# A change to a kernel

A Trainium2 kernel in raw Bass. Each change is traced through the code before it is run; then its result is given, and at the end why.

## The inputs

From the reference program:

~~~python
D_MODEL = 1024
BATCH = 1
SEQ = 1024
DEPTH = 2
DEC_BATCH = 8
DEC_SEQ = 4
PAST_LEN = 256
PAGE_SIZE = 128
N_A_LAYERS = DEPTH // 2
N_B_LAYERS = DEPTH - N_A_LAYERS
D_RNN = D_MODEL
N_RG_BLOCKS = 8
RG_BLOCK = D_RNN // N_RG_BLOCKS
RG_CONV_W = 4
RG_C = 8.0
HEAD_DIM = 64
N_HEADS = D_MODEL // (2 * HEAD_DIM)
D_K = N_HEADS * 2 * HEAD_DIM
D_V = N_HEADS * 2 * HEAD_DIM
ATTN_SCALE = HEAD_DIM ** -0.5
D_FF = 3 * D_MODEL
FFN_CONV_W = 3
N_BUCKETS = 32
MAX_DISTANCE = 128
Q_BLOCK = 128
EPS = 1e-6
NEG_INF = -1e30
kernel_name = 'yoco_rglru_diffattn_step'
~~~

The reference program's inputs, by name, type and shape:

~~~text
x_prompt: float32 [1, 1024, 1024]
x_sample: float32 [8, 4, 1024]
state_rglru_h: float32 [1, 8, 1024]
state_rglru_conv: float32 [1, 8, 3, 1024]
state_ffn_conv: float32 [2, 8, 2, 6144]
cache_k: float32 [20, 128, 8, 2, 64]
cache_v: float32 [20, 128, 8, 128]
page_table: int32 [8, 2]
rel_bias: float32 [32, 8]
norm_mix: float32 [2, 1024]
norm_ffn: float32 [2, 1024]
final_norm: float32 [1024]
rg_w_in: float32 [1, 1024, 2048]
rg_conv_w: float32 [1, 4, 1024]
rg_conv_b: float32 [1, 1024]
rg_w_a: float32 [1, 8, 128, 128]
rg_b_a: float32 [1, 1024]
rg_w_x: float32 [1, 8, 128, 128]
rg_b_x: float32 [1, 1024]
rg_lambda: float32 [1, 1024]
rg_w_out: float32 [1, 1024, 1024]
kv_norm: float32 [1024]
w_kv: float32 [1024, 2048]
attn_w_q: float32 [1, 1024, 1024]
lam_q1: float32 [1, 64]
lam_k1: float32 [1, 64]
lam_q2: float32 [1, 64]
lam_k2: float32 [1, 64]
attn_subln: float32 [1, 128]
attn_w_o: float32 [1, 1024, 1024]
ffn_w_up: float32 [2, 1024, 6144]
ffn_conv_w: float32 [2, 3, 6144]
ffn_conv_b: float32 [2, 6144]
ffn_w_down: float32 [2, 3072, 1024]
~~~

## The kernel

This version passes the check below. Parts that the changes do not touch are left out, as marked.

~~~python
from contextlib import ExitStack
import numpy as np
import concourse.bass as bass
from concourse import mybir
P = 128
D = 1024
KT = D // P
SEQ = 1024
NB, NS = 8, 4
TS = NB * NS
T = SEQ + TS
NCH = 3
# ... lines 13 to 17 left out
NH = 8
# ... lines 19 to 56 left out
    return 2 * n + 3 if n < 6 else n + 8
def accs_after():
    out = [0] * (2 * KT)
    for n in range(KT):
        out[unit_rec(n)] = acc_rec(n) + 1
        out[unit_gate(n)] = acc_gate(n) + 1
    out += [A_OUT + o + 1 for o in range(KT)]
    def ffn(a):
        r = [up_acc(a, 0, j) + 1 for j in range(4)]
        for g in range(GROUPS):
            if g + 1 < GROUPS:
                r += [up_acc(a, g + 1, j) + 1 for j in range(4)]
            r += [down_acc(a, g, 3) + 1, down_acc(a, g, 7) + 1]
        return r
    out += ffn(A_F0)
    out += [A_A + 1, A_A + 2] + [None] * (3 * NH - 2)
    out += [A_O + o + 1 for o in range(KT)]
    return out + ffn(A_F1)
AFTER = accs_after()
assert len(AFTER) == NU
C_GMIX0, C_GFFN0, C_GKV, C_GMIX1, C_GFFN1, C_GOUT = (8 * i for i in range(6))
C_RGW = 48
C_RGB = C_RGW + RW * KT
C_BA = C_RGB + KT
C_BX = C_BA + KT
C_LAM = C_BX + KT
C_SUB = C_LAM + KT
C_FW = C_SUB + 1
NFC = (FW + 1) * 2 * FT
NCOL = C_FW + 2 * NFC
REL0 = SEQ - 1
LINE = SEQ + P
SROWS = 2 * TS
NKEY = PAST + NS
SCOLS = TS + PAST
TILES = (0, 7, 1, 6, 2, 5, 3, 4)
STEPS = NH * 8
LEAD = 16
RATE = 9
PRODUCTS = (3 * NH - 2) * NCH * KT
def tile_of(g):
    return TILES[g % 8]
def halves(g):
    return tile_of(g) // 4 + 1
def filled(g):
    return min(LEAD + RATE * (g + 1), PRODUCTS)
def chunks_by(g, more):
    return min(LEAD + RATE * g + more, PRODUCTS) // KT
def ring_order():
# ... lines 106 to 122 stand in the diff
def program(nc, I, O, S):
    F32, F32R, I32 = mybir.dt.float32, mybir.dt.float32r, mybir.dt.int32
    ALU, ACT = mybir.AluOpType, mybir.ActivationFunctionType
    X_AXIS = mybir.AxisListType.X
    with ExitStack() as ctx:
        top = [(nc.sbuf_base + 63) // 64 * 64]
        def at(name, shape, dt, offset):
            assert offset + 4 * int(np.prod(shape[1:])) <= nc.sbuf_usable_end, name
            return nc.alloc_sbuf_tensor_at(name, shape, dt, offset=offset)
        def sb(name, shape, dt=F32):
            t = at(name, shape, dt, top[0])
            top[0] += (4 * int(np.prod(shape[1:])) + 31) // 32 * 32
            return t
        b0 = top[0]
        X = sb("x", [P, KT, T])
        a0 = top[0]
        Y = sb("y", [P, KT, T])
        n0 = top[0]
        XNH = sb("xn_hi", [P, KT, T], F32R)
        XNL = sb("xn_lo", [P, KT, T], F32R)
        n1 = top[0]
        w0 = top[0]
        WRAW = sb("w_raw", [P, 2, KT, P])
        WHI = sb("w_hi", [P, 2, KT, P], F32R)
        WLO = sb("w_lo", [P, 2, KT, P], F32R)
        w1 = top[0]
        COL = sb("columns", [P, NCOL])
        ONES = sb("ones", [P, P])
        IDENT = sb("ident", [P, P])
        EPSC = sb("eps", [P, 1])
        CARRY = sb("carriers", [P, 11])
        HBA = sb("half_b_a", [P, KT])
        HBX = sb("half_b_x", [P, KT])
        SP2 = sb("softplus_twice", [P, KT])
        SPM = sb("softplus_minus_4", [P, KT])
        SPT = sb("softplus_tmp", [P, 4, KT])
        NLAM = sb("neg_lambda", [P, 4])
        SUBG = sb("subln_scaled", [P, 1])
        CROW = sb("sample_row_factor", [P, 1])
        T8 = sb("tmp8", [P, NB])
        RST = sb("rg_conv_state", [P, KT, NB, RW - 1])
        H0 = sb("rg_h_state", [P, KT, NB])
        RTAIL = sb("rg_conv_tails", [P, KT, NB + 1, RW - 1])
        HTAIL = sb("rg_h_tails", [P, KT, NB + 1])
        r0 = top[0]
        RINV = sb("inverse_rms", [P, T])
        l0 = top[0]
        LINEW = 1088
        Z = [sb(f"line{i}", [P, LINEW]) for i in range(7)]
# ... lines 172 to 199 left out
        for p, place in enumerate((xr, yr)):
            for name, hi, lo in (("q", QHI, QLO), ("k", KHI, KLO)):
                hi.append(place(f"{name}_high{p}", [P, SEQ], F32R))
                lo.append(place(f"{name}_low{p}", [P, SEQ], F32R))
# ... lines 204 to 217 left out
        SMK = cr("sample_mask", [SROWS, TS])
        QP = cr("q_padded", [P, NB * (SROWS + 1)])
        QD = cr("q_dense", [P, SROWS])
        KS = cr("k_sample", [P, TS])
        VS = cr("v_sample", [TS, P])
        OQ = fr("o_q", [P, 2, 8, P])
        OSM = fr("o_sample", [P, NH, TS])
        OSQ = fr("o_sample_sq", [P, NH, TS])
        SW = fr("sample_w_t", [P, NPG, TS])
        SWN = fr("sample_w_new_t", [TS, TS])
        SC1 = fr("sample_c1", [P, NPG, TS])
        SCN = fr("sample_c1_new", [TS, TS])
# ... lines 230 to 234 left out
        PS = ctx.enter_context(nc.psum_tensor("psum", [P, 8, 512], F32))
# ... lines 236 to 266 left out
        ev_done, ev_free = sem("ev_done"), [sem("ev_free0"), sem("ev_free1")]
# ... lines 268 to 276 left out
        osm_done, sosq_done, sostd_done, son_done, osh_done, osl_done = (
            sem(n) for n in ("osm_done", "sosq_done", "sostd_done", "son_done", "osh_done", "osl_done"))
# ... lines 279 to 306 left out
        def bank(e):
            return 6 + EV[e] % 2
        def wait_event(eng, *e):
            eng.wait_ge(ev_done, EV[e] + 1)
        def wait_event_read(eng, *e):
            eng.wait_ge(ev_free[EV[e] % 2], EV[e] // 2 + 1)
# ... lines 313 to 330 left out
        def _(sp):
# ... lines 332 to 357 left out
            def sample_bias(h):
                for r in range(2 * NS):
                    off = REL0 - PAST - r % NS
                    sp.dma_start(SBI[r * NB:(r + 1) * NB, TS:SCOLS + NS],
# ... lines 362 to 385 left out
            for h in range(NH):
# ... lines 387 to 389 left out
                if h + 1 < NH:
                    wait_event(sp, "scores", h)
                    key_pages(h + 1)
                    wait_event_read(sp, "scores", h)
# ... lines 394 to 422 left out
        def _(pool):
            pool.memset(ONES[:, :], 1.0).then_inc(pool_const, 1)
            pool.memset(EPSC[:, :], EPS).then_inc(pool_const, 1)
            pool.memset(IDENT[:, :], 0.0).then_inc(pool_const, 1)
            pool.wait_ge(pool_const, 3)
            pool.affine_select(out=IDENT[:, :], in_=IDENT[:, :], compare_op=ALU.not_equal, fill=1.0,
# ... lines 429 to 476 left out
            for r in range(2 * NS):
                pool.wait_ge(mask_done, r + 1)
                pool.affine_select(out=SMK[:, :].rearrange("p (b s) -> p b s", b=NB),
                                   in_=SMK[:, :].rearrange("p (b s) -> p b s", b=NB),
                                   compare_op=ALU.not_equal, fill=0.0, base=-NB * r,
# ... lines 482 to 525 left out
        def _(pe):
# ... lines 527 to 544 left out
            def norm_sum(r):
                pe.wait_ge(sum_done, KT * (r + 1))
                pe.matmul(PS[:, 6, :], ONES[:, :], Z[2][:, 0:512], start=True, stop=True)
                pe.matmul(PS[:, 7, :], ONES[:, :], Z[2][:, 512:SEQ], start=True, stop=True
                          ).then_inc(sum_mm, 1)
                pe.wait_ge(root_done, 2 * r + 1)
                pe.matmul(PS[:, 6, 0:TS], ONES[:, :], Z[2][:, SEQ:T], start=True, stop=True
# ... lines 552 to 635 left out
            def fill(n):
                for j in range(pos[0], min(pos[0] + n, PRODUCTS)):
                    q, k = divmod(j, KT)
                    m, c = divmod(q, NCH)
                    if j == 0:
                        wait_read(pe, A_A)
                    if q >= 2 and k == 0:
                        pe.wait_ge(raw_done, q - 1)
                    if c == 0 and k == 0:
                        pe.wait_ge(w_lo, U_A + 2 + m + 1)
                    s, cols = (U_A + m) % 2, slice(c * CH, (c + 1) * CH)
                    pe.matmul(PS[:, q % 2, 0:CH], WHI[:, s, k, :], XNH[:, k, cols],
                              start=(k == 0), stop=False)
                    pe.matmul(PS[:, q % 2, 0:CH], WLO[:, s, k, :], XNH[:, k, cols],
                              start=False, stop=False)
                    last = pe.matmul(PS[:, q % 2, 0:CH], WHI[:, s, k, :], XNL[:, k, cols],
                                     start=False, stop=(k == KT - 1))
                    if k == KT - 1:
                        last.then_inc(chunk_done, 1)
                pos[0] = min(pos[0] + n, PRODUCTS)
            def open_event(*e):
                if EV[e] >= 2:
                    pe.wait_ge(ev_free[EV[e] % 2], EV[e] // 2)
                return bank(e)
            def scores(g):
                h, t = divmod(g, 8)
                i, p = tile_of(g), h % 2
                n = (i + 1) * P
                if t == 0:
                    pe.wait_ge(qkl_done, 2 * h + 2)
                if g:
                    pe.wait_ge(ttr_done, 2 * g)
                for b in range(0, n, 512):
                    w = min(512, n - b)
                    for j, (q, k) in enumerate(((QHI, KHI), (QLO, KHI), (QHI, KLO))):
                        for c in range(2):
                            rows = slice(c * HD, (c + 1) * HD)
                            last = pe.matmul(PS[:, 2 + 2 * c + b // 512, 0:w],
                                             q[p][rows, i * P:(i + 1) * P], k[p][rows, b:b + w],
                                             start=(j == 0), stop=(j == 2))
                            if j == 2 and b + w == n:
                                last.then_inc(s_done, 1)
            def turn_weights(g):
                pe.wait_ge(wc_done, g + 1)
                for half in range(halves(g)):
                    z = open_event("w", g, half)
                    for b in range(4 * half, min(4 * half + 4, tile_of(g) + 1)):
                        last = pe.transpose(PS[:, z, (b % 4) * P:(b % 4 + 1) * P],
                                            PR0[g % 4][:, b * P:(b + 1) * P], IDENT[:, :])
                    last.then_inc(ev_done, 1)
            def values(g):
                i, p = tile_of(g), g // 8 % 2
                wait_weights_read(pe, g)
                if g % 8 == 0:
                    wait_event_read(pe, "v", g // 8, 1)
                z = open_event("o", g)
                for b in range(i + 1):
                    last = pe.matmul(PS[:, z, 0:P], WTS[g % 2][:, b * P:(b + 1) * P], V[p][:, b, :],
                                     start=(b == 0), stop=(b == i))
                last.then_inc(ev_done, 1)
            def turn_values(h):
                n = 3 * h + 2
                wait_raw(pe, n)
                for half in range(2):
                    z = open_event("v", h, half)
                    for b in range(4):
                        j = 4 * half + b
                        last = pe.transpose(PS[:, z, b * P:(b + 1) * P],
                                            RAW[n % 2][:, j * P:(j + 1) * P], IDENT[:, :])
                    last.then_inc(ev_done, 1)
                z = open_event("v", h, 2)
                pe.transpose(PS[0:TS, z, 0:P], RAW[n % 2][:, SEQ:T], IDENT[:, :]).then_inc(ev_done, 1)
            def sample_scores(h):
                pe.wait_ge(kc_in, 256 * (h + 1))
                pe.wait_ge(qs_done, h + 1)
                pe.wait_ge(ks_done, h + 1)
                z = open_event("scores", h)
                pe.matmul(PS[0:SROWS, z, 0:TS], QD[:, :], KS[:, :], start=True, stop=True)
                for b in range(NB):
                    last = pe.matmul(PS[0:SROWS, z, TS:SCOLS], QP[:, b * SROWS:(b + 1) * SROWS],
                                     KC[:, NPG * b:NPG * (b + 1), :].rearrange("p g s -> p (g s)"),
                                     start=(b == 0), stop=(b == NB - 1))
                last.then_inc(ev_done, 1)
            def sample_weights(h):
                pe.wait_ge(spn_done, h + 1)
                z = open_event("weights", h)
                pe.transpose(PS[0:TS, z, 0:SROWS], SPR[:, 0:TS], IDENT[0:SROWS, 0:SROWS])
                for g in range(NPG):
                    last = pe.transpose(PS[:, z, (g + 1) * SROWS:(g + 2) * SROWS],
                                        SPR[:, TS + g * P:TS + (g + 1) * P],
                                        IDENT[0:SROWS, 0:SROWS])
                last.then_inc(ev_done, 1)
            def sample_output(h):
                pe.wait_ge(vc_in, 256 * (h + 1))
                pe.wait_ge(sw_done, 2 * h + 2)
                wait_event_read(pe, "v", h, 2)
                z = open_event("output", h)
                pe.matmul(PS[:, z, 0:TS], VS[:, :], SWN[:, :].rearrange("p (s b) -> p b s", s=NS),
                          start=True, stop=False)
                for b in range(NB):
                    for g in range(NPG):
                        last = pe.matmul(PS[:, z, NS * b:NS * (b + 1)], VC[:, NPG * b + g, :],
                                         SW[:, g, b:TS:NB], start=False,
                                         stop=(b == NB - 1 and g == NPG - 1))
                last.then_inc(ev_done, 1)
            def turn_output(h, half):
                pe.wait_ge(on_done, h + 1)
                z = open_event("ot", h, half)
                for b in range(4):
                    last = pe.transpose(PS[:, z, b * P:(b + 1) * P], OQ[:, h % 2, 4 * half + b, :],
                                        IDENT[:, :])
                last.then_inc(ev_done, 1)
            def project(ks):
                for k in ks:
                    pe.wait_ge(nlo_done, 4 * KT + k + 1)
                    for j in range(2):
                        if k == 0:
                            pe.wait_ge(w_lo, U_O + j + 1)
                        last = product(j, k, A_O + j, XNH[:, k, :], XNL[:, k, :], k == 0, k == KT - 1)
                        if k == KT - 1:
                            last.then_inc(acc_done, 1)
# ... lines 757 to 792 stand in the diff
            turn_output(NH - 1, 0)
            turn_output(NH - 1, 1)
            project((NH - 1,))
            for s in range(2, KT):
                unit(U_O + s, A_O + s, release=(s == KT - 1))
            wait_event_read(pe, "ot", NH - 1, 0)
            wait_event_read(pe, "ot", NH - 1, 1)
            ffn(1, U_F1, A_F1, 5 * KT, 3)
            wait_read(pe, A_F1 + F_ACCS - 1)
            norm_sum(4)
        @block.scalar
        def _(act):
            step = Steps(act, act_step)
            def square(r, k):
                if k >= 2:
                    act.wait_ge(sum_done, KT * r + k - 1)
                act.activation(Z[k % 2][:, 0:T], X[:, k, :], ACT.Square).then_inc(sq_done, 1)
            def high(gain, k):
                act.activation(XNH[:, k, :], X[:, k, :], ACT.Copy, scale=col(gain + k)
                               ).then_inc(nhi_done, 1)
            def root(r):
                act.wait_ge(sum_mm, 2 * r + 1)
                act.activation(RINV[:, 0:SEQ].rearrange("p (b t) -> p b t", b=2), PS[:, 6:8, :],
                               ACT.Sqrt, bias=EPSC[:, :], scale=1.0 / D).then_inc(root_done, 1)
                act.wait_ge(sum_mm, 2 * r + 2)
                act.activation(RINV[:, SEQ:T], PS[:, 6, 0:TS], ACT.Sqrt, bias=EPSC[:, :],
                               scale=1.0 / D).then_inc(root_done, 1)
            def norm_after_units(r, a0, gain, released):
                for k in range(KT - 1):
                    wait_read(act, a0 + k)
                    square(r, k)
                for k in range(KT - 1):
                    act.wait_ge(xn_free, KT - 1 + released + k + 1)
                    high(gain, k)
                wait_read(act, a0 + KT - 1)
                high(gain, KT - 1)
                square(r, KT - 1)
                root(r)
            act.dma_start(LAMV[:, :, :], I["lam"]).then_inc(lam_in, 16)
            for k in range(KT):
                act.dma_start(X[:, k, :], I["x"][:, k, :]).then_inc(x_in[k], 16)
            act.dma_start(TAB[0:BUCKETS, :], I["rel_bias"]).then_inc(tab_in, 16)
            act.dma_start(HOT[:, :], I["one_hot"]).then_inc(tab_in, 16)
            act.dma_start(RST[:, :, :, :], I["rg_conv_state"]).then_inc(rst_in, 16)
            act.dma_start(H0[:, :, :], I["rg_h_state"]).then_inc(rst_in, 16)
            act.dma_start(FST[:, :, :, :], I["ffn_state"][0]).then_inc(fst_in, 16)
            act.wait_ge(pool_const, 4)
            def bias_line():
                act.wait_ge(line_mm, 1)
                act.activation(BLN[:, 0:SEQ].rearrange("h (c n) -> h c n", c=2), PS[0:NH, 6:8, :],
                               ACT.Copy, scale=-1.0).then_inc(line_read, 1)
# ... lines 844 to 853 left out
            act.activation(SPT[:, 1], SPT[:, 0], ACT.Exp, scale=-1.0).then_inc(act_const, 1)
# ... lines 855 to 860 left out
            def tap(n):
# ... lines 862 to 867 left out
                act.activation(Z[6][:, 0:m], Z[4][:, 0:m], ACT.Identity, scale=col(C_RGW + n),
                               bias=col(C_RGB + n)).then_inc(rec_tap, 1)
# ... lines 870 to 878 left out
            def recurrence(n):
# ... lines 880 to 882 left out
                act.activation(as_acc(Z[6][:, 0:T]), acc(acc_diag(n)), ACT.Tanh, scale=0.5,
                               bias=HBA[:, n:n + 1]).then_inc(acc_free[acc_diag(n) % 2], 1)
                wait_acc(act, acc_diag(n) + 1)
                act.wait_ge(h_done, n + 1)
                act.activation(as_acc(Z[1][:, 0:T]), acc(acc_diag(n) + 1), ACT.Tanh, scale=0.5,
                               bias=HBX[:, n:n + 1]).then_inc(acc_free[(acc_diag(n) + 1) % 2], 1)
                wait_read(act, acc_diag(n))
                act.activation(Z[2][:, 0:T], Z[6][:, 0:T], ACT.Tanh, scale=SP2[:, n:n + 1],
                               bias=SP2[:, n:n + 1]).then_inc(s_ready, 1)
                act.activation(Z[3][:, 0:T], Z[6][:, 0:T], ACT.Exp, scale=SPM[:, n:n + 1],
                               bias=SPM[:, n:n + 1])
                act.wait_ge(s_ready, n + 1)
                act.activation(Z[2][:, 0:T], Z[2][:, 0:T], ACT.Sqrt).then_inc(sqrt_ready, 1)
# ... lines 896 to 920 left out
            def ffn(l, a0):
                q = FS[l]
                TMP = (Z[6], Z[3])
                def up(g, i=None):
                    for t in range(2):
                        f = 2 * g + t
                        for v in range(2):
# ... lines 928 to 944 left out
                            act.activation(TMP[v][:, 0:m], Z[4 + v][:, 0:m], ACT.Identity,
                                           scale=w0, bias=wb).then_inc(q["tap_done"], 1)
# ... lines 947 to 981 left out
            def sample_queries(h):
                if h == 0:
                    act.wait_ge(q_zero, 2)
                else:
                    wait_event(act, "scores", h - 1)
                for c in range(2):
                    q = slice(c * HD, (c + 1) * HD)
                    new = RAW[3 * h % 2][q, SEQ:T].rearrange("p (b s) -> p b s", b=NB)
                    act.activation(QP[q, :].rearrange("p (b x) -> p b x", x=SROWS + 1)[
                        :, :, c * TS:(c + 1) * TS:NB], new, ACT.Copy)
                    last = act.activation(QD[q, c * TS:(c + 1) * TS].rearrange(
                        "p (s b) -> p b s", s=NS), new, ACT.Copy)
                last.then_inc(qs_done, 1)
            def keys_out(h):
                n = 3 * h + 1
                act.dma_start(O["k"][:, h, :], RAW[n % 2][:, :]).then_inc(kv_out[n % 2], 16)
                if h:
                    wait_event(act, "scores", h - 1)
                act.activation(KS[:, :], RAW[n % 2][:, SEQ:T], ACT.Copy).then_inc(ks_done, 1)
            def values_out(h):
                n = 3 * h + 2
                wait_raw(act, n)
                act.dma_start(O["v"][:, h, :], RAW[n % 2][:, :]).then_inc(kv_out[n % 2], 16)
                for half in range(2):
                    wait_event(act, "v", h, half)
                    act.activation(V[h % 2][:, 4 * half:4 * half + 4, :].rearrange("p t e -> p (t e)"),
                                   PS[:, bank(("v", h, half)), :], ACT.Copy
                                   ).then_inc(ev_free[EV["v", h, half] % 2], 1)
                wait_event(act, "v", h, 2)
                if h:
                    wait_event(act, "output", h - 1)
                act.activation(VS[:, :], PS[0:TS, bank(("v", h, 2)), 0:P], ACT.Copy
                               ).then_inc(ev_free[EV["v", h, 2] % 2], 1)
            def weights_back(g):
                if g >= 2:
                    wait_event(act, "o", g - 2)
                n = (tile_of(g) + 1) * P
                for half in range(halves(g)):
                    e = ("w", g, half)
                    wait_event(act, *e)
                    lo, hi = 512 * half, min(n, 512 * half + 512)
                    act.activation(WTS[g % 2][:, lo:hi], PS[:, bank(e), 0:hi - lo], ACT.Copy
                                   ).then_inc(ev_free[EV[e] % 2], 1)
            def exponentials(g):
                h, i = g // 8, tile_of(g)
                for c in range(2):
                    act.wait_ge(ttr_done, 2 * g + c + 1)
                    pr = PR[c][g % (4 - 2 * c)][:, 0:(i + 1) * P]
                    act.activation(pr, pr, ACT.Exp, scale=-1.0, bias=MX[:, g % 4, c:c + 1],
                                   accum_out=SSUM[:, h % 2, c, i:i + 1]).then_inc(e_done, 1)
            def square_sum(g):
                h, i = g // 8, tile_of(g)
                wait_event_read(act, "o", g)
                if g:
                    act.wait_ge(osq_done, g)
                act.activation(JUNK[:, :], OQ[:, h % 2, i, :], ACT.Square,
                               accum_out=SQS[:, h % 2, i:i + 1]).then_inc(osq_done, 1)
            def deviation(h):
                act.wait_ge(var_done, h + 1)
                act.activation(SM[:, 2], SM[:, 1], ACT.Sqrt, scale=1.0 / P).then_inc(std_done, 1)
            def output_back(h, half):
                e = ("ot", h, half)
                if h and half == 0:
                    act.wait_ge(o_out, 16 * h)
                wait_event(act, *e)
                act.activation(OTB[:, 512 * half:512 * (half + 1)], PS[:, bank(e), :], ACT.Copy,
                               scale=SUBG[:, :]).then_inc(ev_free[EV[e] % 2], 1)
                if half == 1:
                    wait_event_read(act, "ot", h, 0)
                    wait_event_read(act, "ot", h, 1)
                    act.dma_start(S["o"][:, h, :], OTB[:, :]).then_inc(o_out, 16)
            def sample_exponentials(h):
                wait_event_read(act, "scores", h)
                act.activation(SPR[:, :], SPR[:, :], ACT.Exp, scale=-1.0, bias=SST[:, 0:1],
                               accum_out=SST[:, 1:2]).then_inc(sexp_done, 1)
            def sample_second(h):
                e = ("weights", h)
                wait_event(act, *e)
                if h:
                    act.wait_ge(sw_done, 2 * h)
                act.activation(SC1[:, :, :], PS[:, bank(e), SROWS:3 * SROWS].rearrange(
                    "p (g r) -> p g r", g=NPG)[:, :, TS:SROWS], ACT.Copy).then_inc(sc1_done, 1)
                act.activation(SCN[:, :], PS[0:TS, bank(e), TS:SROWS], ACT.Copy).then_inc(sc1_done, 1)
            def high_o(h):
                act.wait_ge(o_back[h], 16)
                act.activation(XNH[:, h, 0:SEQ], XNL[:, h, 0:SEQ].bitcast(F32), ACT.Copy
                               ).then_inc(nhi_done, 1)
            high_qk(0)
            sample_queries(0)
            high_qk(1)
# ... lines 1072 to 1093 stand in the diff
                    sample_queries(h + 1)
                if t == 6 and h + 1 < NH:
                    high_qk(3 * h + 4)
# ... lines 1097 to 1118 stand in the diff
                e = ("ot", NH - 1, half)
                wait_event(act, *e)
                act.activation(XNH[:, NH - 1, 512 * half:512 * (half + 1)], PS[:, bank(e), :], ACT.Copy,
                               scale=SUBG[:, :]).then_inc(nhi_done if half else osh_done, 1)
            act.dma_start(FST[:, :, :, :], I["ffn_state"][1]).then_inc(fst_in, 16)
            norm_after_units(3, A_O, C_GFFN1, KT - 1)
            act.wait_ge(fst_in, 32)
            ffn(1, A_F1)
            for k in range(KT):
                wait_read(act, down_acc(A_F1, GROUPS - 1, k))
                square(4, k)
            root(4)
        @block.vector
        def _(dve):
            step = Steps(dve, dve_step)
            MUL, ADD, SUB = ALU.mult, ALU.add, ALU.subtract
            def conv_first(src, tmp, taps, bias, hist):
                n = SEQ + NB * (hist + NS)
                if bias is not None:
                    step(dve.tensor_scalar(tmp[:, 0:n], src[:, 0:n], taps[0], bias, MUL, ADD))
                for j in range(1, hist):
                    step(dve.scalar_tensor_tensor(tmp[:, 0:n], src[:, j:j + n], taps[j],
                                                  tmp[:, 0:n], MUL, ADD))
            def conv_last(src, tmp, dst, taps, hist, signal):
                dve.scalar_tensor_tensor(dst[:, 0:SEQ], src[:, hist:hist + SEQ], taps[hist],
                                         tmp[:, 0:SEQ], MUL, ADD)
                dve.scalar_tensor_tensor(dst[:, SEQ:T].rearrange("p (b s) -> p b s", b=NB),
                                         samples(src, hist)[:, :, hist:hist + NS], taps[hist],
                                         samples(tmp, hist)[:, :, 0:NS], MUL, ADD
                                         ).then_inc(signal, 1)
            def evac_line(a, line, hist, i=None, m=0):
                wait_acc(dve, a, i, m)
                b = 3 * (a % 2)
                c2, left = 2 * CH, SEQ - 2 * CH
                dve.tensor_tensor(line[:, hist:hist + c2].rearrange("p (c t) -> p c t", c=2),
                                  PS[:, b:b + 2, 0:CH],
                                  RINV[:, 0:c2].rearrange("p (c t) -> p c t", c=2), MUL)
                dve.tensor_tensor(line[:, hist + c2:hist + SEQ], PS[:, b + 2, 0:left],
                                  RINV[:, c2:SEQ], MUL)
                dve.tensor_tensor(samples(line, hist)[:, :, hist:hist + NS],
                                  PS[:, b + 2, left:CH].rearrange("p (b s) -> p b s", b=NB),
                                  RINV[:, SEQ:T].rearrange("p (b s) -> p b s", b=NB), MUL
                                  ).then_inc(acc_free[a % 2], 1)
            def evac(a, line, i=None, m=0):
                wait_acc(dve, a, i, m)
                dve.tensor_tensor(as_acc(line), acc(a), as_acc(RINV[:, :]), MUL
                                  ).then_inc(acc_free[a % 2], 1)
            def add_square(r, k):
                dve.wait_ge(sq_done, KT * r + k + 1)
# ... lines 1168 to 1412 left out
            def evac_chunks(upto):
                for q in range(taken[0], upto):
                    m, c = divmod(q, NCH)
                    n = m + 2
                    cols = slice(c * CH, (c + 1) * CH)
                    if c == 0:
                        line_free(n)
                    dve.wait_ge(chunk_done, q + 1)
                    if n % 3 == 0:
                        dve.scalar_tensor_tensor(RAW[n % 2][:, cols], PS[:, q % 2, 0:CH], -HD ** -0.5,
                                                 RINV[:, cols], MUL, MUL).then_inc(raw_done, 1)
                    else:
                        dve.tensor_tensor(RAW[n % 2][:, cols], PS[:, q % 2, 0:CH], RINV[:, cols], MUL
                                          ).then_inc(raw_done, 1)
                taken[0] = max(taken[0], upto)
            def output_rows(g):
                h, i = g // 8, tile_of(g)
                wait_event(dve, "o", g)
                if g >= 16 and g % 8 == 0:
                    wait_event(dve, "ot", h - 2, 1)
                e = EV["o", g]
                dve.tensor_copy(OQ[:, h % 2, i, :], PS[:, 6 + e % 2, 0:P]).then_inc(ev_free[e % 2], 1)
# ... lines 1435 to 1462 left out
            def variance(h):
                dve.wait_ge(osq_done, 8 * (h + 1))
                s0 = SSUM[:, h % 2, 0, :]
                if h:
                    dve.wait_ge(std_done, h)
                step(dve.tensor_tensor(SM[:, 1], s0, s0, MUL))
                dve.scalar_tensor_tensor(SM[:, 1], SM[:, 1], P * EPS, SQS[:, h % 2, :], MUL, ADD
                                         ).then_inc(var_done, 1)
            def scaled(h):
                dve.wait_ge(std_done, h + 1)
                step(dve.reciprocal(SM[:, 2], SM[:, 2]))
                dve.tensor_tensor(OQ[:, h % 2, :, :], OQ[:, h % 2, :, :],
                                  SM[:, 2].unsqueeze(2).to_broadcast([P, 8, P]), MUL
                                  ).then_inc(on_done, 1)
            def sample_biases(h):
                dve.wait_ge(sb_in, 128 * (h + 1))
                dve.wait_ge(mask_done, 2 * NS + 1)
                dve.tensor_tensor(SBI[:, 0:TS].rearrange("p (b s) -> p b s", b=NB),
                                  SBI[:, SCOLS:SCOLS + NS].unsqueeze(1).to_broadcast([SROWS, NB, NS]),
                                  SMK[:, :].rearrange("p (b s) -> p b s", b=NB), ADD
                                  ).then_inc(sb_ready, 1)
            def sample_biased(h):
                e = EV["scores", h]
                wait_event(dve, "scores", h)
                if h:
                    wait_event(dve, "weights", h - 1)
                dve.wait_ge(sb_ready, h + 1)
                dve.memset(CARRY[:, 3:4], 0.0)
                dve.tensor_tensor_reduce(SPR[:, :], PS[0:SROWS, 6 + e % 2, 0:SCOLS], SBI[:, 0:SCOLS],
                                         1.0, 3e38, ADD, ALU.min, SST[:, 0:1]
                                         ).then_inc(ev_free[e % 2], 1)
            def sample_normalized(h):
                dve.wait_ge(sexp_done, h + 1)
                step(dve.reciprocal(SST[:, 2:3], SST[:, 1:2]))
                dve.tensor_scalar(SPR[:, :], SPR[:, :], SST[:, 2:3], CROW[0:SROWS, :], MUL, MUL
                                  ).then_inc(spn_done, 1)
            def sample_combined(h):
                e = EV["weights", h]
                z = 6 + e % 2
                dve.wait_ge(sc1_done, 2 * h + 2)
                if h:
                    wait_event(dve, "output", h - 1)
                dve.tensor_tensor(SWN[:, :], PS[0:TS, z, 0:TS], SCN[:, :], ADD).then_inc(sw_done, 1)
                dve.tensor_tensor(SW[:, :, :], PS[:, z, SROWS:3 * SROWS].rearrange(
                    "p (g r) -> p g r", g=NPG)[:, :, 0:TS], SC1[:, :, :], ADD).then_inc(sw_done, 1)
                dve.wait_ge(sw_done, 2 * h + 2)
                dve.memset(CARRY[:, 4:5], 0.0).then_inc(ev_free[e % 2], 1)
            def sample_rows(h):
                e = EV["output", h]
                wait_event(dve, "output", h)
                dve.tensor_copy(OSM[:, h, :], PS[:, 6 + e % 2, 0:TS]).then_inc(ev_free[e % 2], 1)
            def low_o(h):
                dve.wait_ge(nhi_done, 4 * KT + h + 1)
                dve.tensor_tensor(XNL[:, h, 0:SEQ], XNL[:, h, 0:SEQ].bitcast(F32),
# ... lines 1517 to 1549 stand in the diff
            step(dve.reciprocal(OSQ[:, :, :], OSQ[:, :, :]))
            dve.tensor_tensor(OSM[:, :, :], OSM[:, :, :], OSQ[:, :, :], MUL).then_inc(son_done, 1)
            dve.wait_ge(osh_done, 1)
            dve.scalar_tensor_tensor(XNL[:, :, SEQ:T], OSM[:, :, :], SUBG[:, :],
                                     XNH[:, :, SEQ:T].bitcast(F32), MUL, SUB).then_inc(osl_done, 1)
            low_o(NH - 2)
            output_rows(STEPS - 2)
            output_rows(STEPS - 1)
            variance(NH - 1)
            scaled(NH - 1)
            for half in range(2):
                e = EV["ot", NH - 1, half]
                cols = slice(512 * half, 512 * (half + 1))
                dve.wait_ge(*((nhi_done, 4 * KT + NH) if half else (osh_done, 2)))
                dve.scalar_tensor_tensor(XNL[:, NH - 1, cols], PS[:, 6 + e % 2, :], SUBG[:, :],
                                         XNH[:, NH - 1, cols].bitcast(F32), MUL, SUB
                                         ).then_inc(ev_free[e % 2], 1)
            dve.wait_ge(ev_free[EV["ot", NH - 1, 0] % 2], EV["ot", NH - 1, 0] // 2 + 1)
            dve.wait_ge(ev_free[EV["ot", NH - 1, 1] % 2], EV["ot", NH - 1, 1] // 2 + 1)
            dve.memset(CARRY[:, 6:7], 0.0).then_inc(nlo_done, 1)
            dve.wait_ge(x_back, 16)
            norm_after_units(3, A_O, 5, C_GFFN1)
            ffn(1, A_F1)
            for k in range(KT):
                add_to_x(down_acc(A_F1, GROUPS - 1, k), k)
                add_square(4, k)
            inverse(4)
            for k in range(KT):
                dve.scalar_tensor_tensor(Y[:, k, :], X[:, k, :], col(C_GOUT + k), RINV[:, :],
                                         MUL, MUL).then_inc(yt_done, 1)
_OUTPUTS = {
    "y": (P, KT, T), "rg_h": (P, KT, NB + 1), "rg_conv": (P, KT, NB + 1, RW - 1),
    "ffn_conv": (2, P, 2 * FT, NB + 1, FW - 1), "k": (P, KT, T), "v": (P, KT, T),
}
def _tiles(a, rest=()):
    a = np.asarray(a)
    return a.reshape(a.shape[0] // P, P, *a.shape[1:]).swapaxes(0, 1)
def _weight_units(w):
    k, n = w.shape
    return w.reshape(k // P, P, n // P, P).transpose(2, 1, 0, 3)
def _ffn_units(up, down):
    u = _weight_units(up)
    d = down.reshape(GROUPS, 2, P, 2, 4, P).transpose(0, 3, 2, 4, 1, 5).reshape(GROUPS, 2, P, KT, P)
    ups = [np.stack([u[f], u[FT + f]]) for f in range(FT)]
    parts = [ups[0], ups[1]]
    for g in range(GROUPS):
        if g + 1 < GROUPS:
            parts += [ups[2 * g + 2], ups[2 * g + 3]]
        parts.append(d[g])
# ... lines 1599 to 1610 left out
def kernel(x_prompt, x_sample, state_rglru_h, state_rglru_conv, state_ffn_conv, cache_k, cache_v,
# ... lines 1612 to 1618 left out
    x = np.concatenate([f["x_prompt"].reshape(SEQ, D), f["x_sample"].reshape(TS, D)])
# ... lines 1620 to 1677 left out
~~~

## The check

Each version is built for the chip and then run in the instruction-level simulator with its race detector on. The run must end, and the outputs must be finite and agree with the reference within bounds. A version can fail by a data race, a semaphore race, a deadlock, NaN or inf, wrong values, a read of memory that it has not written, or a refusal by the build. The simulator fills memory that was never written with NaN and refuses most reads of bytes that still belong to an earlier tile.

## Change 1, to the kernel above

~~~diff
--- before.py
+++ after.py
@@ -106,17 +106,17 @@
     order = []
     for g in range(STEPS + 3):
         h, t = divmod(g, 8)
+        if g >= 3:
+            order.append(("o", g - 3))
         if 2 <= g < STEPS + 2:
             order += [("w", g - 2, b) for b in range(halves(g - 2))]
-        if g < STEPS and t == 2:
+        if g < STEPS and t == 1:
             order += [("v", h, 0), ("v", h, 1), ("v", h, 2)]
-        if g < STEPS and t in (1, 3, 5):
+        if g < STEPS and t in (0, 2, 4):
             order.append((("scores", "weights", "output")[t // 2], h))
-        if g >= 3:
-            order.append(("o", g - 3))
-        if g < STEPS and h and t >= 6:
-            order.append(("ot", h - 1, t - 6))
-        if g == STEPS:
+        if g < STEPS and h and t in (5, 6):
+            order.append(("ot", h - 1, t - 5))
+        if g == STEPS - 2:
             order.append(("squares",))
     return order + [("ot", NH - 1, 0), ("ot", NH - 1, 1)]
 EV = {e: n for n, e in enumerate(ring_order())}
@@ -757,36 +757,36 @@
             fill(LEAD)
             for g in range(STEPS):
                 h, t = divmod(g, 8)
-                scores(g)
-                fill(RATE // 3)
+                if g >= 3:
+                    values(g - 3)
                 if g >= 2:
                     turn_weights(g - 2)
+                scores(g)
+                fill(RATE)
+                if t == 0:
+                    sample_scores(h)
+                if t == 1:
+                    turn_values(h)
                 if t == 2:
-                    turn_values(h)
-                fill(RATE // 3)
-                if t == 1:
-                    sample_scores(h)
-                if t == 3:
                     sample_weights(h)
-                if t == 5:
+                if t == 4:
                     sample_output(h)
-                if g >= 3:
-                    values(g - 3)
-                fill(RATE - 2 * (RATE // 3))
-                if h and t >= 6:
-                    turn_output(h - 1, t - 6)
+                if h and t in (5, 6):
+                    turn_output(h - 1, t - 5)
+                if g == STEPS - 2:
+                    pe.wait_ge(sosq_done, 1)
+                    z = open_event("squares")
+                    pe.matmul(PS[:, z, 0:NH * TS], ONES[:, :],
+                              OSQ[:, :, :].rearrange("p h t -> p (h t)"),
+                              start=True, stop=True).then_inc(ev_done, 1)
+            values(STEPS - 3)
             turn_weights(STEPS - 2)
-            values(STEPS - 3)
-            pe.wait_ge(sosq_done, 1)
-            z = open_event("squares")
-            pe.matmul(PS[:, z, 0:NH * TS], ONES[:, :], OSQ[:, :, :].rearrange("p h t -> p (h t)"),
-                      start=True, stop=True).then_inc(ev_done, 1)
-            turn_weights(STEPS - 1)
             pe.wait_ge(raw_done, PRODUCTS // KT)
             pe.wait_ge(ttr_done, 2 * STEPS)
             pe.wait_ge(osl_done, 1)
             project(range(0, 2))
             values(STEPS - 2)
+            turn_weights(STEPS - 1)
             project(range(2, 4))
             values(STEPS - 1)
             project(range(4, NH - 1))
@@ -1072,22 +1072,25 @@
             keys_out(0)
             for g in range(STEPS):
                 h, t = divmod(g, 8)
-                if h and t == 7:
-                    output_back(h - 1, 0)
-                if h > 1 and t == 0:
-                    output_back(h - 2, 1)
-                if t == 4:
+                if h and t >= 6:
+                    output_back(h - 1, t - 6)
+                if g == STEPS - 1:
+                    wait_event(act, "squares")
+                    act.activation(OSQ[:, :, :].rearrange("p h t -> p (h t)"),
+                                   PS[:, bank(("squares",)), 0:NH * TS], ACT.Sqrt, scale=1.0 / P,
+                                   bias=EPSC[:, :]).then_inc(ev_free[EV["squares",] % 2], 1)
+                if t == 3:
                     sample_second(h)
+                if t == 2:
+                    values_out(h)
                 if g >= 2:
                     weights_back(g - 2)
-                if t == 2:
-                    values_out(h)
                 exponentials(g)
-                if t == 2:
+                if t == 1:
                     sample_exponentials(h)
-                if g >= 4:
-                    square_sum(g - 4)
-                if h and t == 4:
+                if g >= 3:
+                    square_sum(g - 3)
+                if h and t == 3:
                     deviation(h - 1)
                 if t == 4 and h + 1 < NH:
                     high_qk(3 * h + 3)
@@ -1097,22 +1100,17 @@
                     keys_out(h + 1)
                 if g >= STEPS - 6:
                     high_o(g - (STEPS - 6))
-                if g == STEPS - 2:
+                if g == STEPS - 3:
                     act.wait_ge(osm_done, 1)
                     act.activation(OSQ[:, :, :], OSM[:, :, :], ACT.Square).then_inc(sosq_done, 1)
-            output_back(NH - 2, 1)
             weights_back(STEPS - 2)
-            square_sum(STEPS - 4)
-            wait_event(act, "squares")
-            act.activation(OSQ[:, :, :].rearrange("p h t -> p (h t)"),
-                           PS[:, bank(("squares",)), 0:NH * TS], ACT.Sqrt,
-                           scale=1.0 / P, bias=EPSC[:, :]).then_inc(ev_free[EV["squares",] % 2], 1)
-            weights_back(STEPS - 1)
             act.wait_ge(son_done, 1)
             act.activation(XNH[:, :, SEQ:T], OSM[:, :, :], ACT.Copy, scale=SUBG[:, :]
                            ).then_inc(osh_done, 1)
             high_o(NH - 2)
-            for g in range(STEPS - 3, STEPS):
+            square_sum(STEPS - 3)
+            weights_back(STEPS - 1)
+            for g in range(STEPS - 2, STEPS):
                 square_sum(g)
             deviation(NH - 1)
             for half in range(2):
@@ -1517,33 +1515,32 @@
                                   XNH[:, h, 0:SEQ].bitcast(F32), SUB).then_inc(nlo_done, 1)
             for g in range(STEPS):
                 h, t = divmod(g, 8)
-                if g >= 4:
-                    output_rows(g - 4)
-                if t == 2:
+                if t == 1:
                     sample_biased(h)
-                if t == 4:
+                if t == 3:
                     sample_combined(h)
-                if t == 6:
+                if t == 5:
                     sample_rows(h)
+                if g >= 3:
+                    output_rows(g - 3)
                 biased(g)
-                evac_chunks(chunks_by(g, RATE // 3))
+                evac_chunks(chunks_by(g, 0))
                 if g:
                     combine(g - 1)
-                if t == 1:
+                if t == 0:
                     sample_biases(h)
-                if t == 3:
+                if t == 2:
                     sample_normalized(h)
+                if h and t == 3:
+                    variance(h - 1)
                 if h and t == 4:
-                    variance(h - 1)
-                if h and t == 5:
                     scaled(h - 1)
-                if g == STEPS - 2:
+                if g == STEPS - 3:
                     wait_event_read(dve, "output", NH - 1)
                     dve.memset(CARRY[:, 5:6], 0.0).then_inc(osm_done, 1)
-                evac_chunks(chunks_by(g, 2 * (RATE // 3)))
+                evac_chunks(chunks_by(g, RATE // 2 + 1))
                 if g >= STEPS - 6:
                     low_o(g - (STEPS - 6))
-            output_rows(STEPS - 4)
             combine(STEPS - 1)
             output_rows(STEPS - 3)
             wait_event_read(dve, "squares")
~~~

### Trace

Step 1. The hunks, in order.
- `ring_order`: `("o", g-3)` goes first in a step, before `w`; `v` moves from t=2 to t=1, scores/weights/output to t=0/2/4, `ot` to t=5/6, and `squares` to g=62. This changes EV numbers, banks 6/7 and the `ev_free` thresholds.
- PE: `values(g-3)`, `turn_weights(g-2)`, `scores(g)`, one `fill(RATE)`, then the head events; new tail.
- ACT: `output_back` at t=6/7, the squares root at g=63, `sample_second` at t=3, `values_out` before `weights_back`, `sample_exponentials` at t=1, `square_sum(g-3)`, `deviation` at t=3.
- ACT tail: `sosq_done` at g=61; high parts before `square_sum(61)` and `weights_back(63)`.
- DVE: sample work and `output_rows(g-3)` one step earlier, evacuations at `chunks_by(g,0)` and `chunks_by(g,5)`, variance/scaled at t=3/4, `osm_done` at g=61.

Step 2. Does PE open events in ring order? At g=0 the ring has scores; at g=1 v0, v1, v2; at g=2 w(0,0) and weights. PE issues `sample_scores(0)`, `turn_values(0)`, `turn_weights(0)`, `sample_weights(0)`. At g=62: o(59), w(60), ot(6,1), squares in both. After the loop the ring gives o(61), w(62), o(62), w(63,0), w(63,1), o(63), ot(7,0), ot(7,1). PE gives `values(61)`, `turn_weights(62)`, `values(62)`, `turn_weights(63)`, `values(63)`, `turn_output` twice. The orders are equal, so each `ev_done` count waited for means the right event.

Step 3. `open_event` waits for the event two back. t=0 and t=1: scores(h) precedes o, w0. w0 needs scores freed by `sample_biased(h)`, which DVE runs at t=1 before `output_rows` and `biased(g)`. It needs `sb_ready` h+1 from t=0. A second half w1 needs o(g-3) freed, by DVE `output_rows(g-3)`, also ahead of `biased(g)`. No loop through `scores(g)`.

Step 4. v2 needs v0 freed. That happens in ACT `values_out(h)`, in ACT's step t=2, while PE still stands in step t=1. Can ACT get there? Its step 1 needs `ttr_done` for scores(8h+1), which PE issued before `turn_values`; `sample_exponentials` needs scores read, done; `square_sum(g-3)` needs o(g-3) read, done. In step 2 nothing precedes `values_out`, and it frees v0 and v1 before asking for v2. Had `weights_back(g-2)` stayed first, it would have waited for a w event behind v2; the moved line breaks that cycle.

Step 5. `turn_values(h)` needs RAW of n=3h+2, so 9h+3 chunks. DVE at t=1 takes (16+72h+9+5)//8 = 9h+3. PE has min(72h+34, 528) products issued, and 72h+24 suffice. DVE's way there is `sample_biased(h)`, `output_rows(g-3)`, `biased`, evacuation and `combine(g-1)`, all fed earlier.

Step 6. Can `fill(9)` stall? At g it starts at most chunk (24+9g)//8, needing `raw_done` (16+9g)//8. The first evacuation supplies exactly `chunks_by(g,0)` = (16+9g)//8, from products of earlier steps. First trip: chunk 3 needs 2, supplied 2. g=20: chunk 25 needs 24, supplied 24. Last fill, g=56: (16+504)//8=65 supplied, chunk 65 needs 64. The equality is tight but it holds.

Step 7. RAW reuse. Chunk 9h+6 overwrites the value row of head h; (21+9t)//8 reaches 7 at t=4, after `values_out` at t=2. Chunk 9h+9 comes at t=7 and needs the readers of RAW(3h+3), whose `high_qk` is at t=4. Its six chunks, 9h+6, exist by t=3. `high_qk(3h+4)` at t=6 needs 9h+9 = (21+54)//8 more than 9h, supplied in the same DVE step. The body of `line_free` is left out.

Step 8. t=2 and t=3. Weights need `spn_done`; `sample_normalized` at t=2 follows the t=1 exponentials and `scores(g)`. At t=3 w0 needs weights freed: ACT `sample_second` precedes `weights_back`, and DVE `sample_combined` precedes `output_rows`. DVE reads that bank only after `sc1_done` 2h+2, so ACT and DVE do not collide in it (the Trainium skill's PSUM page makes such a collision an error).

Step 9. t=4 to t=7. Output is freed by `sample_rows` at t=5, ahead of w0's need. `square_sum(8h-1)` runs at ACT t=2, `variance(h-1)` at DVE t=3, `deviation` at ACT t=3, `scaled` at DVE t=4, then `turn_output` at PE t=5. ot0 and ot1 are freed at the head of ACT t=6 and t=7, before `weights_back`. Is OQ overwritten early? Head h+1's first `output_rows` falls at 8(h+1)+3 and waits for ot(h-1,1).

Step 10. Other buffers. WTS[g%2] is written in step g after event o(g-4), issued by PE at g-1. PR0[g%4] is last read by `turn_weights(g-4)` at PE step g-2, before `scores(g)`; matmuls complete in order. V[h%2] is written after event v(h), later than all reads of head h-2. VS waits for output h-1, SPR for weights h-1, and SC1 for `sw_done`.

Step 11. Squares. `sample_rows(7)` runs at g=61, `osm_done` in that step, ACT squares OSM at g=61, and PE waits `sosq_done` at g=62. The squares event is freed by ACT at g=63 before `weights_back(61)`, whose w0 needs it; o(60) needs ot(6,1), freed just before. DVE takes the reciprocal after `wait_event_read(dve, "squares")`.

Step 12. Tail. PE waits `osl_done` after w(62). ACT: `weights_back(62)`, `son_done`, `osh_done`. DVE: `combine(63)`, `output_rows(61)`, reciprocal, `son_done`, `osl_done`. None needs PE beyond w(62). w(63,1) needs o(62) freed, by DVE after `low_o(6)`, which needs `high_o(6)`, now before ACT's `weights_back(63)`. So that closes too. o(63) needs w(63,0), freed by ACT before it asks for w(63,1). `square_sum`, `output_rows` and `weights_back` each cover every g once.

Step 13. Early start: event 0 uses bank 6 without an `ev_free` wait at g=0. `qs_done` comes from ACT after its earlier norm read of bank 6; v0 in bank 7 waits `raw_done`, whose products need RINV. Keys, sample bias and mask are needed one step earlier. In the shown SP lines `key_pages(h+1)` waits only for scores h; the weight-load waits around it and Pool's order are left out.

Step 14. Weighing: no race, wrong count or cycle is found in the printed lines. The riskiest new access is v2 opening at t=1 while its freer sits in ACT's next step; `values_out(h)` placed before `weights_back(g - 2)` closes it. The remaining risk is in unseen SP and Pool waits. The forecast is a pass.

Verdict before the run: it passes the check (chance of passing: 83 in 100).

### Result

The version passed the check. It also gave the right result on a Trainium2 chip.

## Why change 1 passed

A near version deadlocked:

~~~text
DeadlockException: Deadlock detected!
simulate(): machine quiescent with 52 timeline(s) still parked — deadlock:
  core 0 I-13990: parked on SemWait { wait: SyncWait { sync_type: semaphore, id: 185, ant_name: Some("ev_free1"), wait_mode: sem_ge_imm, wait_value: Some(107), wait_reg: None }, receive_overhead_ns: 29 }
  core 0 I-140
~~~

From that version to this one:

~~~diff
--- before.py
+++ after.py
@@ -1075,4 +1075,9 @@
                 if h and t >= 6:
                     output_back(h - 1, t - 6)
+                if g == STEPS - 1:
+                    wait_event(act, "squares")
+                    act.activation(OSQ[:, :, :].rearrange("p h t -> p (h t)"),
+                                   PS[:, bank(("squares",)), 0:NH * TS], ACT.Sqrt, scale=1.0 / P,
+                                   bias=EPSC[:, :]).then_inc(ev_free[EV["squares",] % 2], 1)
                 if t == 3:
                     sample_second(h)
@@ -1099,9 +1104,4 @@
                     act.wait_ge(osm_done, 1)
                     act.activation(OSQ[:, :, :], OSM[:, :, :], ACT.Square).then_inc(sosq_done, 1)
-                if g == STEPS - 1:
-                    wait_event(act, "squares")
-                    act.activation(OSQ[:, :, :].rearrange("p h t -> p (h t)"),
-                                   PS[:, bank(("squares",)), 0:NH * TS], ACT.Sqrt, scale=1.0 / P,
-                                   bias=EPSC[:, :]).then_inc(ev_free[EV["squares",] % 2], 1)
             weights_back(STEPS - 2)
             act.wait_ge(son_done, 1)
~~~

The rule comes from the code. `open_event` waits until the event two places back, in the same bank, has been freed, so an engine must free an event before it waits for a later one whose opening depends on that.

`ring_order` holds 225 events. Near the end, `squares` is 213, `("o", 60)` is 214 and `("w", 61, 0)` is 215. At g=63, PE's `turn_weights(g - 2)` opens 215 only at `ev_free1` >= 107, and the 107th increment there is the one that frees `squares`.

In this version ACT frees it under `if g == STEPS - 1:` at the head of the step, before `weights_back(g - 2)` waits for 215. The near version kept the same block at the end of the step. ACT waited in `weights_back(61)` for 215, and PE waited for ACT's free.

The message shows `ev_free1` with value 107. It names no engine, but I-13990 is likely PE's wait. DVE's later `wait_event_read(dve, "squares")` has the same value. But DVE would stop first in `biased(63)`, since `scores(63)` comes behind PE's wait.

The placing of `values_out(h)` before `weights_back(g - 2)` guards v2 in the same way. Its removal was not run.

The trace in hindsight. The forecast was right. Step 11 decided it: "freed by ACT at g=63 before weights_back(61), whose w0 needs it". That is the exact cycle of the near version. Step 14 ranked v2 at t=1 as the riskiest access. That is a parallel case closed in step 4, while the run broke the `squares` place. No step's conclusion is false, but step 7 has a slip in "Its six chunks, 9h+6": with `NCH = 3` the row of n=3h+3 has three chunks, 9h+3 to 9h+5, and 9h+6 is the running count that must be reached. The other counts in steps 6, 7 and 12 recompute as written.

Steps 7 and 13 rested partly on left-out lines: `line_free`, and the SP and Pool waits. The pass settles these doubts for the checked run.

To carry over. When events that share alternating banks are reordered across engines, number the events around each moved one. Then check that the freeing engine frees event n before it waits for event n+2 or for anything that PE issues behind it, the last-step special blocks included.
